# A change to a kernel

A Trainium2 kernel in Tile. Each change is traced through the code before it is run; then its result is given, and at the end why.

## The inputs

From the reference program:

~~~python
D_MODEL = 1024
BATCH = 1
SEQ = 512
DEPTH = 2
DEC_BATCH = 1
DEC_SEQ = 1024
PAST_LEN = 128
N_MIXERS = 2
N_A_LAYERS = (DEPTH + 1) // 2
N_B_LAYERS = DEPTH // 2
A_HEADS = 8
A_Q_LORA = 384
A_KV_LORA = 256
A_NOPE = 128
A_ROPE = 64
A_V = 128
A_WIDTH = A_HEADS * A_V
A_IN = A_Q_LORA + A_KV_LORA + A_ROPE + A_WIDTH
ROPE_THETA = 10000.0
Q_BLOCK = 128
B_WIDTH = 2 * D_MODEL
B_GROUPS = 8
B_GROUP_DIM = B_WIDTH // B_GROUPS
B_CHUNK = 128
B_IN = 3 * B_WIDTH
RMS_EPS = 1e-6
LN_EPS = 1e-5
kernel_name = "hybrid_mla_gmlp_encoder"
_first_inputs = setup_inputs
_narrow_inputs = setup_inputs
~~~

The reference program's inputs, by name, type and shape:

~~~text
x_prompt: float32 [1, 512, 1024]
x_sample: float32 [1, 1024, 1024]
norm_g: float32 [2, 1024]
final_g: float32 [1024]
a_w_in: float32 [1, 1024, 1728]
a_q_norm: float32 [1, 384]
a_kv_norm: float32 [1, 256]
a_w_q_up: float32 [1, 384, 1536]
a_w_kv_up: float32 [1, 256, 2048]
a_w_out: float32 [1, 1024, 1024]
b_w_in: float32 [1, 1024, 6144]
b_ln_g: float32 [1, 2048]
b_ln_b: float32 [1, 2048]
b_w_s: float32 [1, 8, 128, 128]
b_b_s: float32 [1, 8, 128]
b_w_out: float32 [1, 2048, 1024]
~~~

## The kernel

This version passes the check below. Parts that the changes do not touch are left out, as marked.

~~~python
from contextlib import ExitStack
import numpy as np
import concourse.bass as bass
import concourse.tile as tile
from concourse import mybir
from concourse.masks import make_identity
F32 = mybir.dt.float32
F32R = mybir.dt.float32r
AF = mybir.ActivationFunctionType
ALU = mybir.AluOpType
AX = mybir.AxisListType
D = 1024
KD = D // 128
TP, TS = 512, 1024
# ... lines 15 to 18 left out
C = 512
V_NG0, V_NG1, V_FG, V_QG, V_KVG, V_LG, V_LB = 0, 8, 16, 24, 27, 29, 45
N_VEC = 61
H = 384
# ... lines 23 to 25 left out
class Weights:
# ... lines 27 to 29 left out
        self.raw, self.made, self.parts = {}, {}, {}
        self.n_dma = self.n_split = 0
        self.ahead, self.dma_ahead = ahead, dma_ahead
    def _load(self, i):
        src = self.srcs[self.order[i]]
# ... lines 35 to 41 left out
        self.raw[i] = t, n
    def _split(self, i):
        made = self.made.pop(i, None)
        raw, n = made(*self.raw.pop(i, ())) if made else self.raw.pop(i)
# ... lines 46 to 69 left out
def trunk_kernel(tc, A):
# ... lines 71 to 74 left out
    def open_pool(name, side="left", **kw):
        es_p = ExitStack()
        p = es_p.enter_context(tc.tile_pool(
            name=name, bufs=1, side=side, reuse_waits="tile", **kw))
        opened[name] = es_p
        return p
    def close_pool(name):
        opened.pop(name).close()
# ... lines 83 to 90 left out
    for G in range(2):
# ... lines 92 to 100 left out
    def step(fn, *keys):
        prog.append((keys, fn))
    st = {}
    def mm_tile(name="mm"):
        return st["ps"].tile([128, C], F32, tag=st["mm"], bufs=4, name=name)
    def big_tile(name="big"):
        return st["ps"].tile([128, 2 * C], F32, tag="big", bufs=2, name=name)
    def tmp(name="tmp", dtype=F32):
        return st["tp"].tile([128, C], dtype, tag="tmp", bufs=5, name=name)
# ... lines 110 to 115 left out
    def split(hi, lo, src):
        act.copy(hi, src)
        dve.tensor_tensor(out=lo, in0=src, in1=hi.bitcast(F32), op=ALU.subtract)
# ... lines 119 to 134 left out
    def ones_mm(parts):
        ps = mm_tile("ps_n")
        pe.matmul(ps, st["onesr"], parts[0], start=True, stop=False)
        pe.matmul(ps, st["onesr"], parts[1], start=False, stop=True)
        return ps
    def norm_r(parts, n_feat, eps=RMS_EPS):
        ps = ones_mm(parts)
# ... lines 142 to 152 left out
        ps = mm_tile("ps_st")
# ... lines 154 to 159 left out
        ps = mm_tile("ps_bc")
# ... lines 161 to 164 left out
    def sq_acc(acc, src, first, on_dve=False):
# ... lines 166 to 177 left out
    def vec(i):
        return st["vec"][:, i:i + 1]
    def new_acc():
        return st["ap"].tile([128, C], F32, tag="acc", bufs=st["acc_n"], name="acc")
    def setup():
# ... lines 183 to 193 left out
        st["one"] = const.tile([128, 2], F32, name="one")
# ... lines 195 to 198 left out
        st["vec"] = const.tile([128, N_VEC], F32, name="vec")
# ... lines 200 to 202 left out
        for g in range(3):
            for k in range(KD):
                st["x1d", g, k] = st["dram"].tile([128, C], F32, name=f"x1_{g}_{k}")
# ... lines 206 to 210 left out
    class AIn:
# ... lines 212 to 231 left out
        def stats0(self, c):
            st["n0", self.b, c] = split_tmp(st.pop(("acc", self.b, c)))
# ... lines 234 to 239 left out
        def stats2(self, c):
            if self.b == "s":
                bc = bcast_rstd(st.pop(("r0", self.b, c)))
            else:
                bc = ones_mm(st.pop(("n1", self.b, c)))
# ... lines 245 to 252 left out
        def evac(self, f, c):
            b, n_ch = self.b, self.n_ch
            ps = st.pop(("aps", b, f, c))
            rbc = st["rbc", b, c]
            cc = slice(c * C, (c + 1) * C)
            if f < 5:
                if c == 0:
                    st["raw", b, f] = st["gp", b].tile(
                        [128, n_ch * C], F32, tag="g", bufs=8, name="raw")
                raw = st["raw", b, f][:, cc]
                dve.tensor_tensor(out=raw, in0=ps, in1=rbc, op=ALU.mult)
                first = f in (0, 3)
# ... lines 265 to 267 left out
            elif f == 5:
# ... lines 269 to 280 left out
                if c == 0:
                    for nm in ("krh", "krl"):
                        st[nm, b] = st["krp", b].tile([128, n_ch * C], F32R, name=nm)
# ... lines 284 to 299 left out
        def lat2(self, kv, c):
            b = self.b
            bc = (bcast_rstd if b == "s" else ones_mm)(st.pop(("l1", b, kv, c)))
            cc = slice(c * C, (c + 1) * C)
            for f in (3, 4) if kv else (0, 1, 2):
                raw = st["raw", b, f][:, cc]
# ... lines 306 to 312 left out
    def a_in_s():
        a = AIn("s", 2)
        def begin():
# ... lines 316 to 319 left out
            W = st["W"]
# ... lines 321 to 325 left out
        def mm_part(f, c, ks):
            wh, wl = st["w0"][f]
            ps = st["aps", "s", f, c]
            for k in ks:
                hh, hl = st["h", "s", k, c]
# ... lines 331 to 333 left out
        def k_step(k, c):
            def fn():
                if c == 0:
                    raw = st["W"].pool.tile([128, 384], F32, tag="w_raw", bufs=3, name="w0raw")
                    nc.sync.dma_start(out=raw, in_=A["wa0"][k])
                a.load_split(k, c, sq_on_dve=(c == 0))
                if c == 0:
                    for f in range(3):
                        split(st["w0"][f][0][:, ksl(k)], st["w0"][f][1][:, ksl(k)], raw[:, ksl(f)])
                if c == 1 and k == 0:
                    t = [big_tile(), big_tile()]
                    for f in range(3):
                        st["aps", "s", f, 1] = t[f // 2][:, (f % 2) * C:(f % 2 + 1) * C]
                if c == 0 or k < 4:
                    for f in range(3):
                        mm_part(f, c, [k])
                elif k == 7:
                    for f in range(3):
                        mm_part(f, c, range(4, 8))
# ... lines 353 to 383 left out
    def a_in_p(first):
# ... lines 385 to 388 left out
        prep = [begin] + [lambda k=k: a.load_split(k, 0) for k in range(KD)]
# ... lines 390 to 412 left out
    def attention(b, n_ch):
        T = n_ch * C
        nb = 8 if n_ch == 2 else 2
        nv = 2 * n_ch
        def begin():
            ap = st["at", b] = open_pool("att" + b)
            for nm in ("cos", "sin"):
                st[nm] = ap.tile([128, T], F32, name=nm)
                nc.sync.dma_start(out=st[nm], in_=A[nm][:, :T])
        def p_k(h, c):
            def fn():
                wh, wl = st["W"].get(("wh", h))
                ps = mm_tile()
                cc = slice(c * C, (c + 1) * C)
                mm3(ps, [(wh[:, ksl(3 + k)], wl[:, ksl(3 + k)],
                          st["lat", b, 3 + k][0][:, cc], st["lat", b, 3 + k][1][:, cc])
                         for k in range(2)])
                if c == 0:
                    st["k", h] = [st["at", b].tile([128, T], F32R, tag="k" + x, bufs=2, name="k" + x)
                                  for x in "hl"]
                split(st["k", h][0][:, cc], st["k", h][1][:, cc], ps)
            return fn, ("wh", h)
        def p_q(h, c):
            def fn():
                wh, wl = st["W"].get(("wh", h))
                ps = mm_tile()
                cc = slice(c * C, (c + 1) * C)
                mm3(ps, [(wh[:, ksl(k)], wl[:, ksl(k)],
                          st["lat", b, k][0][:, cc], st["lat", b, k][1][:, cc])
                         for k in range(3)])
                st["q", h, c] = [st["at", b].tile([128, C], F32R, tag="q" + x, bufs=2, name="q" + x)
                                 for x in "hl"]
                split(st["q", h, c][0], st["q", h, c][1], ps)
            return fn, ("wh", h)
        def p_qr(p, c):
            cc = slice(c * C, (c + 1) * C)
            def f1():
# ... lines 450 to 454 left out
                qx, qs = st["qx"], st["qs"] = tmp("qx"), tmp("qs")
                act.copy(qx, ps)
# ... lines 457 to 459 left out
            def f2():
                qx, qs = st["qx"], st["qs"]
                dve.tensor_tensor(out=qx, in0=qx, in1=st["cos"][:, cc], op=ALU.mult)
                dve.tensor_tensor(out=qs, in0=qs, in1=st["sin"][:, cc], op=ALU.mult)
            def f3():
                qr = st["qx"]
                dve.tensor_tensor(out=qr, in0=qr, in1=st["qs"], op=ALU.add)
                for e in range(2):
                    t = st["at", b].tile([128, C], F32R, tag="qr", bufs=2 + n_ch, name="qr")
                    s, o = 64 * e, 64 * (1 - e)
                    act.copy(t[s:s + 64], qr[s:s + 64])
                    dve.tensor_tensor(out=t[o:o + 64], in0=qr[s:s + 64],
                                      in1=t[s:s + 64].bitcast(F32), op=ALU.subtract)
                    st["qr", 2 * p + e, c] = t
            return [(f1, ("wp", p)), (f2,), (f3,)]
        def p_v(p, i):
            def fn():
                wh, wl = st["W"].get(("wp", p))
                ps = mm_tile()
                for e in range(2):
                    tt = ksl(2 * i + e)
                    mm3(ps[:, e * 256:(e + 1) * 256],
                        [(st["lat", b, 3 + k][0][:, tt], st["lat", b, 3 + k][1][:, tt],
                          wh[:, 384 + k * 256:640 + k * 256], wl[:, 384 + k * 256:640 + k * 256])
                         for k in range(2)])
                t = [st["at", b].tile([128, 2, 256], F32R, tag=f"v{x}{i}", bufs=1, name="v" + x)
                     for x in "hl"]
                split(t[0].rearrange("p a b -> p (a b)"), t[1].rearrange("p a b -> p (a b)"), ps)
                st["v", p, i] = t
            return fn, ("wp", p)
        def scores(i):
            h, blk = divmod(i, nb)
            s = big_tile("s")
            kh, kl = st["k", h]
            for j2 in range(2):
                qt, kc = (blk, j2) if n_ch == 2 else (2 * blk + j2, 0)
                c, o = divmod(qt, 4)
                o = ksl(o)
                cc = slice(kc * C, (kc + 1) * C)
# ... lines 499 to 501 left out
                for j, (l, r) in enumerate(terms):
# ... lines 503 to 506 left out
        def softmax1(i):
            s = st["s", i]
            sm = st["at", b].tile([128, 4, ns], F32, tag="sm", bufs=4, name="sm")
            dve.tensor_reduce(out=sm[:, 0, :], in_=s.rearrange("p (a b) -> p a b", a=ns),
                              axis=AX.X, op=ALU.max)
            dve.tensor_scalar(out=sm[:, 1, :], in0=sm[:, 0, :], scalar1=-SCALE, scalar2=None,
                              op0=ALU.mult)
            pt = st["at", b].tile([128, ns, T], F32, tag="p", bufs=2, name="p")
            for e in range(ns):
                act.activation(out=pt[:, e, :], in_=s[:, e * T:(e + 1) * T], func=AF.Exp,
                               scale=SCALE, bias=sm[:, 1, e:e + 1], accum_out=sm[:, 2, e:e + 1])
            st["p", i] = pt, sm
        def softmax2(i):
            pt, sm = st["p", i]
            dve.reciprocal(sm[:, 3, :], sm[:, 2, :])
            for e in range(ns):
                dve.tensor_scalar(out=pt[:, e, :], in0=pt[:, e, :], scalar1=sm[:, 3, e:e + 1],
                                  scalar2=None, op0=ALU.mult)
        def transp(i):
            pt = st.pop(("p", i))[0].rearrange("p a b -> p (a b)")
            out = []
            for hf in range(2):
                ps = mm_tile("pst")
                for j in range(4):
                    pe.transpose(ps[:, ksl(j)], pt[:, ksl(hf * 4 + j)], st["ident"])
                out.append(ps)
            st["pst", i] = out
        def transp_evac(i):
            for j2, ps in enumerate(st.pop(("pst", i))):
                hf, e = (j2, i % 2) if n_ch == 2 else (0, j2)
                if e == 0:
                    st["pt", hf] = [st["at", b].tile([128, 4, 256], F32R, tag=f"pt{x}{hf}", bufs=1,
                                                     name="pt" + x) for x in "hl"]
                hi, lo = (t[:, :, ksl(e)] for t in st["pt", hf])
                split(hi, lo, ps.rearrange("p (a b) -> p a b", a=4))
        def pv(ci):
            h, q2 = divmod(ci, 2 * n_ch)
            ps = mm_tile("o")[:, :256]
            oh = ksl(h % 2)
            mm3(ps, [(st["v", h // 2, kt // 2][0][:, kt % 2, oh],
                      st["v", h // 2, kt // 2][1][:, kt % 2, oh],
                      st["pt", kt // 4][0][:, kt % 4, :], st["pt", kt // 4][1][:, kt % 4, :])
                     for kt in range(4 * n_ch)])
            g = st["gate", b, h][:, q2 * 256:(q2 + 1) * 256]
            dve.tensor_tensor(out=g, in0=ps, in1=g, op=ALU.mult)
# ... lines 552 to 554 left out
        first = [(begin,)] + [p_k(0, c) for c in range(n_ch)] + [p_q(0, 0)] + p_qr(0, 0)
        first += [p_v(0, i) for i in range(nv)]
        for h in range(HEADS):
            p = h // 2
            nxt = h + 1 < HEADS
            if n_ch == 2:
                put(h, 0, p_q(h, 1))
                if h % 2 == 0:
# ... lines 563 to 565 left out
                    for i, f in enumerate(p_qr(p, 1)):
# ... lines 567 to 570 left out
                elif nxt:
# ... lines 572 to 574 left out
                    for i, f in enumerate(p_qr(p + 1, 0)):
                        put(h, 4 + i, f)
            else:
# ... lines 578 to 583 left out
                elif nxt:
# ... lines 585 to 588 left out
        def main(weave, filler):
            for i, f in weave:
                pieces.setdefault(i, []).append((f,))
            filler = list(filler)
            for i in range(n + 2):
                pc = pieces.get(i, [])
                if i >= n and filler:
                    step(*filler.pop(0))
# ... lines 597 to 605 left out
                elif n_ch == 2:
# ... lines 607 to 625 left out
            step(lambda: close_pool("att" + b))
        return first, main
    class AOut:
        def __init__(self, b, n_ch, g0):
            self.b, self.n_ch, self.g0 = b, n_ch, g0
        def split_go(self, h, c):
            t = [st["go_pool"].tile([128, C], F32R, name=f"go{x}{h}") for x in "hl"]
            cc = slice(c * C, (c + 1) * C)
            split(t[0], t[1], st["gate", self.b, h][:, cc])
            st["go", self.b, h, c] = t
        def out(self, f, c):
            g = self.g0 + c
            x = tmp("x")
# ... lines 639 to 641 left out
            mm3(ps, [(wh[:, ksl(k)], wl[:, ksl(k)], *st["go", self.b, k, c]) for k in range(KD)])
            dve.tensor_tensor(out=x, in0=ps, in1=x, op=ALU.add)
            nc.sync.dma_start(out=st["x1d", g, f], in_=x)
# ... lines 645 to 647 left out
        def stats0(self, c):
            g = self.g0 + c
            st["n1", g] = split_tmp(st.pop(("acc1", g)))
        def stats(self, c):
            g = self.g0 + c
            r = norm_r(st.pop(("n1", g)), D)
            pool_e.tensor_copy(st["r1"][:, 4 * g:4 * g + 4], r)
    def b_setup():
        bp = st["b2"] = open_pool("b2", side="right")
# ... lines 657 to 676 stand in the diff
            ones = tmp("ones")[:, :128]
            dve.memset(ones, 1.0)
            pe.matmul(rs, ones, st["wsT"][:, i * 4:(i + 1) * 4, :].rearrange("p a b -> p (a b)"),
                      start=True, stop=True)
            bs = tmp("bs")
            nc.sync.dma_start(out=bs, in_=A["bs"][:, i * C:(i + 1) * C].to_broadcast([128, C]))
            for j in range(8):
                d = 8 * i + j
                o = ksl(j // 2)
                dve.scalar_tensor_tensor(out=st["R"][:, d, :], in0=rs[:, o], scalar=vec(V_LB + d),
                                         in1=bs[:, o], op0=ALU.mult, op1=ALU.add)
        return fn
    def sums(o, x11, x12, x21, x22):
        for r, a, b, op in ((1, x21, x22, ALU.add), (0, o[1], x11, ALU.subtract),
                            (2, x11, x21, ALU.subtract), (3, x12, o[0], ALU.subtract)):
# ... lines 692 to 708 stand in the diff
        s, blk = AT[LEFT[i]]
        t = st["Sv", vu] if s else A["wv"][vu]
        return t[:, blk, kt:kt + 2, :].rearrange("p a b -> p (a b)")
    def bv_parts(G, q):
        hi, lo = st["W"].get(("bv", G, q // 2))
        o = slice(q % 2 * C, q % 2 * C + C)
        return hi[:, o], lo[:, o]
    def bu_src(G, n, j):
        w = A["wug"][n].rearrange("p a b -> p (a b)")
# ... lines 718 to 723 left out
        def m1(t, _):
            x = st["a", n, 1] = t
            o = [st["ws"].tile([128, 1024], F32, tag="su", bufs=4, name="su") for _ in range(2)]
            p = [t[:, h * C:(h + 1) * C] for t in o for h in range(2)]
            y = st.pop(("a", n, 0))
            sums(p, y[:, :C], y[:, C:], x[:, :C], x[:, C:])
            for h in range(2):
                nc.sync.dma_start(out=sd[:, h * 1024:(h + 1) * 1024], in_=o[h])
            st["su", n] = o[1]
# ... lines 733 to 735 left out
        if j == 2:
            return None, lambda: (st.pop(("su", n)), 1024)
        return None, lambda: (st.pop(("a", n, 1))[:, C:], C)
    PLACE = ((0, 0), (0, 1), (1, 0), (1, 1), (2, 0), (2, 1), (3, 0))
    def bu_key(G, n, i):
        return "bu", G, n, PLACE[i][0]
    def bu_parts(G, n, i):
# ... lines 743 to 748 stand in the diff
                r = st["r1"][:, 6 * G + 3 * h:6 * G + 3 * h + 3]
                dve.tensor_tensor(out=dg.rearrange("p (a b) -> p a b", a=3),
                                  in0=st["ident"].unsqueeze(1).to_broadcast([128, 3, 128]),
                                  in1=r.unsqueeze(2).to_broadcast([128, 3, 128]), op=ALU.mult)
                t = tmp("sh", F32R), tmp("sl", F32R)
                split(t[0][:, :H], t[1][:, :H], dg)
                st["n2", h] = t
            return fn
        def rb1(h):
            def fn():
                a, b = st.pop(("n2", h))
                ps = mm_tile("ps_n")
# ... lines 761 to 806 stand in the diff
    def bank(role):
        return st["ps"].tile([128, C], F32, tag="x" if role == "X" else "y", bufs=4, name=role)
    def chain3(ps, lhs, rhs, first, last):
        (lh, ll), (rh, rl) = lhs, rhs
        pe.matmul(ps, lh, rh, start=first, stop=False, skip_group_check=True)
        pe.matmul(ps, lh, rl, start=False, stop=False, skip_group_check=True)
        pe.matmul(ps, ll, rh, start=False, stop=last, skip_group_check=True)
    def gather(i, ps, keep, new, n, sink):
        X, Y, Z = (ps.get(r) for r in "XYZ")
        def held(src):
            t = new("t")[:, :n]
            act.copy(t, src[:, :n])
            return t
        if i == 0:
            keep["t1"] = held(X)
        elif i == 1:
            sink(0, 0, keep.pop("t1"), Y[:, :n])
        elif i == 2:
            keep["t2"] = held(X)
        elif i == 3:
            keep["t5"] = held(Z)
        elif i == 4:
            sink(1, 1, keep.pop("t5"), X[:, :n])
        elif i == 5:
            sink(0, 1, keep.pop("t2"), Z[:, :n])
        else:
            sink(1, 0, None, X[:, :n])
    def b_v(G):
        out = []
        for vu in range(2):
            banks = [{} for _ in range(3)]
            keeps = [{} for _ in range(3)]
            def sink_of(j, vu=vu):
                def sink(fi, th, held, ps):
                    tt, fc = 3 * th + j, 2 * vu + fi
# ... lines 842 to 844 left out
                    if held is not None:
                        dve.tensor_tensor(out=c, in0=ps, in1=held, op=ALU.add)
# ... lines 847 to 851 left out
            def new(_):
                return st["pv"].tile([128, C], F32, tag="t", bufs=4, name="t")
            for i in range(7):
                for k in range(4):
                    q = vu * PV + 4 * i + k
                    def fn(i=i, k=k, q=q, banks=banks, keeps=keeps, sink_of=sink_of, new=new):
                        w = bv_parts(G, q)
                        for j in range(3):
                            if k == 0 and i in (0, 1, 3):
                                banks[j][BANK[i]] = bank(BANK[i])
                            chain3(banks[j][BANK[i]], right(i, k, ksl(j)), w,
                                   k == 0 and i in (0, 1, 3), k == 3)
                        if k == 3:
                            for j in range(3):
# ... lines 866 to 879 stand in the diff
                nc.sync.dma_start(out=v, in_=st["v2d", G][:, :, p * 256:(p + 1) * 256])
                for tt in range(6):
                    dve.tensor_scalar(out=v[:, tt, :], in0=v[:, tt, :], scalar1=st["mv"][:, tt, 0:1],
                                      scalar2=st["mv"][:, tt, 3:4], op0=ALU.subtract, op1=ALU.mult)
                st["vin", p] = v
# ... lines 885 to 891 stand in the diff
                part = o[:, th * H:(th + 1) * H]
                if held is not None:
                    dve.tensor_tensor(out=part, in0=ps, in1=held, op=ALU.add)
                    if (fi, th) == (0, 1):
                        act.activation(out=o, in_=o, func=func)
                    elif fi:
                        act.activation(out=part, in_=part, func=func)
                else:
                    act.activation(out=part, in_=ps, func=func)
            for i in range(7):
                def fn(i=i):
                    wh, wl = bu_parts(G, n, i)
                    if i == 0:
                        for _ in range(2):
                            outs.append(st["pu"].tile([128, 2 * H], F32, tag="uo", bufs=6, name="uo"))
                    if i in (0, 1, 3):
                        banks[BANK[i]] = bank(BANK[i])
                    for k in range(4):
                        chain3(banks[BANK[i]][:, :H], (wh[:, ksl(k)], wl[:, ksl(k)]), right(i, k),
# ... lines 911 to 920 stand in the diff
                        pe.matmul(ps[:, ksl(j)], st["vin", p][:, 3 * h + j, ksl(e)], st["wsT"][:, p, :],
                                  start=True, stop=True)
                    dve.scalar_tensor_tensor(
                        out=sv[:, h * H:(h + 1) * H].rearrange("p (a b) -> p a b", a=3),
                        in0=ps[:, :H].rearrange("p (a b) -> p a b", a=3),
                        scalar=vec(V_LG + d),
                        in1=st["R"][:, d:d + 1, :].to_broadcast([128, 3, 128]),
                        op0=ALU.mult, op1=ALU.add)
                dve.tensor_tensor(out=u[e], in0=sv, in1=u[e], op=ALU.mult)
            return fn
        def end(p, u, g):
            def fn():
                for e in range(2):
                    dve.tensor_tensor(out=u[e], in0=u[e], in1=g[e], op=ALU.mult)
# ... lines 935 to 940 stand in the diff
            if p < 7:
# ... lines 942 to 950 stand in the diff
            while t0 < (g + 1) * C:
                G, o = divmod(t0, 2 * H)
# ... lines 953 to 961 stand in the diff
        ys = {}
        def fin0():
            st["f0"] = split_tmp(st.pop(("acc2", g)))
# ... lines 965 to 971 stand in the diff
                dve.scalar_tensor_tensor(out=y, in0=y, scalar=vec(V_FG + f), in1=bc,
                                         op0=ALU.mult, op1=ALU.mult)
                nc.sync.dma_start(out=A["y"][f][:, g * C + o.start:g * C + o.stop], in_=y)
        def half_norm(hf, sq):
            ps = mm_tile("ps_st")
            for j in range(2):
                js = ksl(2 * hf + j)
                pe.matmul(ps[:, j:j + 1], st["acc2", g][:, js], st["one"][:, 0:1],
                          start=True, stop=False)
                pe.matmul(ps[:, j:j + 1], sq[:, ksl(j)], st["one"][:, 0:1], start=False, stop=True)
# ... lines 982 to 984 left out
        def half_scale(hf):
            r = st.pop("hr")
# ... lines 987 to 990 left out
            scale_out(ps[:, :HC], slice(hf * HC, hf * HC + HC))
        def out(f, u, key, o):
            n = o.stop - o.start
            wh, wl = st["W"].get(key)
            if u == 0:
                st["ops", f] = mm_tile()
                st["xr", f] = tmp("xr")
                nc.sync.dma_start(out=st["xr", f][:, :n], in_=st["x1d", g, f][:, o])
# ... lines 999 to 1017 stand in the diff
                hf = o.start // HC
                if (f, hf) in ((6, 0), (7, 1)):
                    a = st["acc2", g][:, o]
                    pool_e.tensor_tensor(out=a, in0=a, in1=sq, op=ALU.add)
                else:
                    st["hsq"] = sq
        todo = [(f, "wbo", slice(0, C)) for f in range(KD)]
        if last:
            lo, hi = slice(0, HC), slice(HC, C)
            todo[6:] = [(6, "wbo", lo), (7, "wbo", lo), (7, "wbo", hi), (6, "wbo2", hi)]
        todo = [(i, *t, u) for i, t in enumerate(todo) for u in range(2)]
        todo[1], todo[2] = todo[2], todo[1]
        for i, f, nm, o, u in todo:
                key = (nm, f, u)
                step(lambda a=(f, u, key, o): out(*a), key)
                if i == 8:
                    step((lambda: half_norm(0, st["hsq"])) if u == 0 else lambda: half_scale(0))
                for e in extra[:1]:
                    step(e)
                extra = extra[1:]
# ... lines 1038 to 1044 stand in the diff
    a_in_s()
    first_s, main_s = attention("s", 2)
    first_p, main_p = attention("p", 1)
    steps(first_s)
    prep_p, mm_p = a_in_p(first_p)
    weave = [(57 + (0 if i == 0 else min(1 + (i - 1) * 6 // 8, 7)), f) for i, f in enumerate(prep_p)]
    main_s(weave, [mm_p[0], mm_p[2]])
    steps(mm_p[1:2] + mm_p[3:])
    out_s, out_p = AOut("s", 2, 0), AOut("p", 1, 2)
    def open_out0():
        close_pool("inp")
        st["go_pool"] = st["ap"] = open_pool("outs0", side="right")
        st["acc_n"] = 2
    step(open_out0)
    weave = [(2 + i, lambda i=i: out_s.split_go(i, 0)) for i in range(KD)]
    main_p(weave, [(lambda f=f: out_s.out(f, 0), ("wao", f)) for f in range(2)])
    def open_out1():
# ... lines 1062 to 1067 stand in the diff
    for f in range(KD):
# ... lines 1069 to 1074 stand in the diff
                step(lambda: st.update(go_pool=st["op"]))
# ... lines 1076 to 1145 stand in the diff
            pass
    seq, live = [], []
    inst = {}
    prog2 = []
    for keys, fn in prog:
        ks = []
        for k in keys:
            if k not in live:
                live.append(k)
                if len(live) > 4:
                    live.pop(0)
# ... lines 1157 to 1159 left out
        prog2.append((ks, fn))
# ... lines 1161 to 1163 left out
    for keys, fn in prog2:
        if "W" in st:
            W = st["W"]
# ... lines 1167 to 1171 left out
        fn()
    for name in list(opened)[::-1]:
        close_pool(name)
# ... lines 1175 to 1181 left out
def _layout(I):
    def kp(w):
        return w.reshape(-1, 128, w.shape[-1]).transpose(1, 0, 2)
    def flat(a):
        return a.reshape(a.shape[:-2] + (-1,))
    A = {}
    A["xs"] = I["x_sample"][0].T.reshape(KD, 128, TS)
    A["xp"] = I["x_prompt"][0].T.reshape(KD, 128, TP)
# ... lines 1190 to 1192 left out
    A["wa0"] = np.ascontiguousarray(kp(wi[:, :384]).transpose(1, 0, 2))
    A["wa"] = np.stack([flat(kp(wi[:, f * 128:(f + 1) * 128])) for f in range(14)])
    wq = I["a_w_q_up"][0].reshape(384, HEADS, 192)
    wkv = I["a_w_kv_up"][0].reshape(256, HEADS, 256)
    A["wh"] = np.stack([np.concatenate([flat(kp(wq[:, h, :128])), flat(kp(wkv[:, h, :128]))], -1)
                        for h in range(HEADS)])
    A["wp"] = np.stack([np.concatenate(
# ... lines 1200 to 1203 left out
    A["wao"] = np.stack([flat(kp(wo[:, f * 128:(f + 1) * 128])) for f in range(8)])
    wb = I["b_w_in"][0]
    def blocks(w):
        n = w.shape[-1] // 2
        return w.reshape(2, 4, 128, 2, n).transpose(2, 3, 0, 1, 4).reshape(128, 4, 4, n)
    A["wv"] = np.stack([blocks(wb[:, 2048 + c * 1024:2048 + (c + 1) * 1024]) for c in range(2)])
    A["wug"] = np.stack([flat(blocks(wb[:, c + p * 256:c + (p + 1) * 256]))
                         for p in range(8) for c in (0, 4096)])
    wo = I["b_w_out"][0]
    A["wbo"] = np.stack([np.stack([
        flat(kp(wo[u * 1024:(u + 1) * 1024, f * 128:(f + 1) * 128])) for u in range(2)])
        for f in range(8)])
    A["wst"] = I["b_w_s"][0].transpose(2, 0, 1)
    A["bs"] = I["b_b_s"][0].reshape(1, 1024)
    A["vec"] = np.concatenate([v.reshape(-1, 128).T for v in (
        I["norm_g"][0], I["norm_g"][1], I["final_g"], I["a_q_norm"][0], I["a_kv_norm"][0],
        I["b_ln_g"][0], I["b_ln_b"][0])], 1)
    A["cos"], A["sin"] = _tables()
    return {k: np.ascontiguousarray(v) for k, v in A.items()}
def kernel(**inputs):
# ... lines 1224 to 1227 left out
    A = {k: nc.dram_tensor(k, a.shape, mybir.dt.from_np(a.dtype), kind="ExternalInput").ap()
         for k, a in arrays.items()}
    A["y"] = nc.dram_tensor("y", (KD, 128, TS + TP), F32, kind="ExternalOutput").ap()
    with tile.TileContext(nc) as tc:
        trunk_kernel(tc, A)
# ... lines 1233 to 1235 left out
~~~

## The check

Each version is built for the chip and then run in the instruction-level simulator with its race detector on. The run must end, and the outputs must be finite and agree with the reference within bounds. A version can fail by a data race, a semaphore race, a deadlock, NaN or inf, wrong values, a read of memory that it has not written, or a refusal by the build. The simulator fills memory that was never written with NaN and refuses most reads of bytes that still belong to an earlier tile. Tile gives a tile its slot at its first write; tiles of one tag take their slots in the order in which the code first writes them, while other ready work may be reordered; a deadlock over slots is found when the kernel is built. The race detector takes semaphore waits and drains, with what follows from them, as order. Queue order serves between TensorE's matmuls and transposes, except in the row-tile case below; on another engine it does not order a compute instruction's write after an earlier compute instruction's read, whatever the distance. It also counts as data races, when nothing orders them, two engines on one PSUM bank and 32-partition quadrant, reads included; two matmuls from different row tiles of one tiling mode into one bank and quadrant; and two Pool instructions in which different Q7 cores both read or both write the same 16 partitions, the cores being counted from each operand's start partition. A wait on an engine's compute instruction covers its earlier compute instructions. Most reads of SBUF or PSUM bytes last written under another tensor's name are refused, padding included.

## Change 1, to the kernel above

~~~diff
--- before.py
+++ after.py
@@ -657,20 +657,21 @@
         st["wsT"] = bp.tile([128, 8, 128], F32, name="wsT")
         nc.sync.dma_start(out=st["wsT"], in_=A["wst"])
         st["R"] = bp.tile([128, 16, 128], F32, name="R")
+        st["mv"] = bp.tile([128, 16, 4], F32, name="mv")
         st["h2a"] = open_pool("h2a", side="right")
-        st["ws"] = open_pool("ws", side="right")
         st["hq"] = open_pool("hq", side="right")
+    def b_dram():
         dp = st["dram"]
         for vu in range(2):
             st["Sv", vu] = dp.tile([128, 4, 4, C], F32, name=f"sv{vu}")
         for i in range(16):
             st["Su", i] = dp.tile([128, 4, C], F32, name=f"su{i}")
+        for k in range(KD):
+            st["yd", k] = dp.tile([128, C], F32, name=f"yd{k}")
         for G in range(2):
             st["v2d", G] = dp.tile([128, 6, 2048], F32, name=f"v2d{G}")
             for d in range(16):
                 st["sd", G, d] = dp.tile([128, 2 * H], F32, name=f"sd{G}_{d}")
-            for k in range(4):
-                st["gbd", G, k] = dp.tile([128, 3 * H], F32, name=f"gbd{G}_{k}")
     def b_bias(i):
         def fn():
             rs = mm_tile("rs")
@@ -692,17 +693,17 @@
             dve.tensor_tensor(out=o[r], in0=a, in1=b, op=op)
     def w_sums(u):
         def fn():
-            vu, kt = divmod(u, 4)
-            raw, sm = ([st["ws"].tile([128, 2, C], F32, tag="su", bufs=4, name=nm) for _ in range(2)]
-                       for nm in ("ws_raw", "ws_sum"))
-            for h in range(2):
-                nc.sync.dma_start(out=raw[h], in_=A["wv"][vu][:, 2 * h:2 * h + 2, kt, :])
-            sums([sm[r // 2][:, r % 2] for r in range(4)], *(raw[b // 2][:, b % 2] for b in range(4)))
-            for h in range(2):
-                nc.sync.dma_start(out=st["Sv", vu][:, 2 * h:2 * h + 2, kt, :], in_=sm[h])
+            vu, kt, hf = u // 8, u // 2 % 4, u % 2
+            o = slice(hf * 256, hf * 256 + 256)
+            t = st["ws"].tile([128, 4, 256], F32, tag="ws", bufs=2, name="ws")
+            nc.sync.dma_start(out=t, in_=A["wv"][vu][:, :, kt, o])
+            for r, a, b, op in ((3, 2, 3, ALU.add), (2, 0, 2, ALU.subtract),
+                                (0, 3, 0, ALU.subtract), (1, 1, 0, ALU.subtract)):
+                dve.tensor_tensor(out=t[:, r, :], in0=t[:, a, :], in1=t[:, b, :], op=op)
+            nc.sync.dma_start(out=st["Sv", vu][:, :, kt, o], in_=t)
         return fn
     AT = {"A11": (0, 0), "A12": (0, 1), "A22": (0, 3),
-          "S2": (1, 0), "S1": (1, 1), "S3": (1, 2), "S4": (1, 3)}
+          "S2": (1, 0), "S4": (1, 1), "S3": (1, 2), "S1": (1, 3)}
     def bv_src(n):
         vu, j = divmod(2 * n, PV)
         i, kt = divmod(j, 4)
@@ -743,6 +744,19 @@
         o = slice(PLACE[i][1] * C, PLACE[i][1] * C + C)
         return [t[:, o] for t in st["W"].get(bu_key(G, n, i))]
     def b_prep(G):
+        Q = {}
+        def load():
+            for k in range(4):
+                Q[k] = st["hq"].tile([128, 4, H], F32, name=f"hQ{k}")
+                for j in range(2):
+                    t0, t1 = 2 * H * G, 2 * H * (G + 1)
+                    while t0 < t1:
+                        g, o = divmod(t0, C)
+                        h, q = divmod(t0 - 2 * H * G, H)
+                        n = min(C - o, H - q, t1 - t0)
+                        nc.sync.dma_start(out=Q[k][:, j + 2 * h, q:q + n],
+                                          in_=st["x1d", g, k + 4 * j][:, o:o + n])
+                        t0 += n
         def rb0(h):
             def fn():
                 dg = tmp("dg")[:, :H]
@@ -761,46 +775,54 @@
                 pe.matmul(ps[:, :H], st["onesr"], a[:, :H], start=True, stop=False)
                 pe.matmul(ps[:, :H], st["onesr"], b[:, :H], start=False, stop=True)
                 if h == 0:
-                    st["rbc1"] = st["hq"].tile([128, 2 * H], F32, tag="rbc", bufs=1, name="rbc")
-                act.copy(st["rbc1"][:, h * H:(h + 1) * H], ps[:, :H])
+                    st["rbc1"] = st["hq"].tile([128, 2, H], F32, name="rbc")
+                act.copy(st["rbc1"][:, h, :], ps[:, :H])
             return fn
-        def one(k):
-            def fn():
-                Q = st["hq"].tile([128, 7, H], F32, tag="hQ", bufs=1, name="hQ")
+        def split_to(k, dst, j, src):
+            n = src.shape[1]
+            hl = [t[:, j * H:(j + n) * H].rearrange("p (a b) -> p a b", a=n) for t in st[dst, k]]
+            split(hl[0], hl[1], src)
+        def first(k):
+            def fn():
+                q = Q[k]
                 for j in range(2):
-                    x = st["hq"].tile([128, 2 * H], F32, tag="hx", bufs=1, name="hx")
-                    t0 = 2 * H * G
-                    while t0 < 2 * H * (G + 1):
-                        g, o = divmod(t0, C)
-                        n = min(C - o, 2 * H * (G + 1) - t0)
-                        nc.sync.dma_start(out=x[:, t0 - 2 * H * G:t0 - 2 * H * G + n],
-                                          in_=st["x1d", g, k + 4 * j][:, o:o + n])
-                        t0 += n
                     dve.scalar_tensor_tensor(
-                        out=Q[:, j:j + 5:4, :], in0=x.rearrange("p (a b) -> p a b", a=2),
-                        scalar=vec(V_NG1 + k + 4 * j),
-                        in1=st["rbc1"].rearrange("p (a b) -> p a b", a=2),
+                        out=q[:, j:j + 3:2, :], in0=q[:, j:j + 3:2, :],
+                        scalar=vec(V_NG1 + k + 4 * j), in1=st["rbc1"],
                         op0=ALU.mult, op1=ALU.mult)
-                for o, a, b in ((3, 4, 0), (2, 5, 3), (4, 5, 4), (6, 1, 2)):
-                    dve.tensor_tensor(out=Q[:, o, :], in0=Q[:, a, :], in1=Q[:, b, :], op=ALU.subtract)
-                nc.sync.dma_start(out=st["gbd", G, k], in_=Q[:, 4:7, :].rearrange("p a b -> p (a b)"))
-                hl = [st["h2a"].tile([128, 4 * H], F32R, tag=f"ga{e}{k}", bufs=1, name="ga" + e)
-                      for e in "hl"]
-                split(hl[0], hl[1], Q[:, 0:4, :].rearrange("p a b -> p (a b)"))
-                st["ga", k] = hl
+                st["ga", k] = [st["h2a"].tile([128, 4 * H], F32R, tag=f"ga{e}{k}", bufs=1, name="ga" + e)
+                               for e in "hl"]
+                split_to(k, "ga", 0, q[:, 0:2, :])
             return fn
-        return [rb0(0), rb0(1), rb1(0), rb1(1)] + [one(k) for k in range(4)]
-    def b_prep2(G):
-        def one(k):
-            def fn():
-                x = st["h2b"].tile([128, 3 * H], F32, tag="gbx", bufs=1, name="gbx")
-                nc.sync.dma_start(out=x, in_=st["gbd", G, k])
-                hl = [st["h2b"].tile([128, 3 * H], F32R, tag=f"gb{e}{k}", bufs=1, name="gb" + e)
-                      for e in "hl"]
-                split(hl[0], hl[1], x)
-                st["gb", k] = hl
+        def second(k):
+            def fn():
+                q = Q[k]
+                dve.tensor_tensor(out=q[:, 2, :], in0=q[:, 3, :], in1=q[:, 2, :], op=ALU.subtract)
+                dve.tensor_tensor(out=q[:, 0, :], in0=q[:, 2, :], in1=q[:, 0, :], op=ALU.add)
+                split_to(k, "ga", 2, q[:, 0:1, :])
             return fn
-        return [one(k) for k in range(4)]
+        def third(k):
+            def fn():
+                q = Q[k]
+                x = tmp("t1")[:, :H].unsqueeze(1)
+                dve.tensor_tensor(out=x, in0=q[:, 3:4, :], in1=q[:, 0:1, :], op=ALU.subtract)
+                split_to(k, "ga", 3, x)
+            return fn
+        def fourth(k):
+            def fn():
+                q = Q[k]
+                st["gb", k] = [st["h2b"].tile([128, 3 * H], F32R, tag=f"gb{e}{k}", bufs=1, name="gb" + e)
+                               for e in "hl"]
+                split_to(k, "gb", 0, q[:, 2:4, :])
+            return fn
+        def fifth(k):
+            def fn():
+                q = Q[k]
+                dve.tensor_tensor(out=q[:, 1, :], in0=q[:, 1, :], in1=q[:, 0, :], op=ALU.subtract)
+                split_to(k, "gb", 2, q[:, 1:2, :])
+            return fn
+        return [load] + [rb0(0), rb0(1), rb1(0), rb1(1)], [
+            [f(k) for k in range(4)] for f in (first, second, third, fourth, fifth)]
     def right(i, k, o=slice(0, H)):
         t, j = (st["ga", k], i) if i < 4 else (st["gb", k], i - 4)
         return [a[:, j * H + o.start:j * H + o.stop] for a in t]
@@ -866,14 +888,14 @@
                                 gather(i, banks[j], keeps[j], new, C, sink_of(j))
                     out.append((fn, ("bv", G, q // 2)))
         def norm():
-            mv = st["mv"] = st["b2"].tile([128, 8, 4], F32, tag="mv", bufs=1, name="mv")
+            mv = st["mv"]
             for tt in range(6):
                 dve.bn_aggr(out=mv[:, tt, 0:2], in_=st.pop(("bn", tt)).rearrange("p a b -> p (a b)"))
             dve.tensor_scalar(out=mv[:, :6, 2], in0=mv[:, :6, 1], scalar1=LN_EPS, scalar2=None, op0=ALU.add)
             pool_e.tensor_tensor(out=mv[:, :6, 3], in0=mv[:, :6, 2], in1=st["mhalf"], op=ALU.pow)
         out.append((norm,))
         return out
-    def b_ug(G):
+    def b_ug(G, early):
         def load_v(p):
             def fn():
                 v = st["pu"].tile([128, 6, 256], F32, tag="vin", bufs=2, name="vin")
@@ -885,7 +907,7 @@
             return fn
         def new(_):
             return st["pu"].tile([128, H], F32, tag="t", bufs=4, name="t")
-        def unit(n, func, outs):
+        def unit(n, func, outs, woven=()):
             banks, keep = {}, {}
             def sink(fi, th, held, ps):
                 o = outs[fi]
@@ -911,10 +933,14 @@
                                k == 0 and i in (0, 1, 3), k == 3)
                     gather(i, banks, keep, new, H, sink)
                 step(fn, bu_key(G, n, i))
+                for s in woven[i:i + 1]:
+                    step(s)
+        def new_sv():
+            return st["pu"].tile([128, 2 * H], F32, tag="sv", bufs=2, name="sv")
         def mix(p, u, e):
             def fn():
                 d = 2 * p + e
-                sv = st["pu"].tile([128, 2 * H], F32, tag="sv", bufs=2, name="sv")
+                sv = st.pop("sv0", None) or new_sv()
                 for h in range(2):
                     ps = bank("sv")
                     for j in range(3):
@@ -935,6 +961,7 @@
                     nc.sync.dma_start(out=st["sd", G, 2 * p + e], in_=u[e])
             return fn
         step(load_v(0))
+        step(lambda: st.update(sv0=new_sv()))
         for p in range(8):
             u, g = [], []
             unit(2 * p, AF.Gelu, u)
@@ -942,9 +969,9 @@
                 step(load_v(p + 1))
             for e in range(2):
                 step(mix(p, u, e))
-            unit(2 * p + 1, AF.Silu, g)
+            unit(2 * p + 1, AF.Silu, g, early if p == 7 else ())
             step(end(p, u, g))
-    def s_load(g, d):
+    def s_load(g, d, pre=0):
         def fn():
             x = tmp("s")
             t0 = g * C
@@ -953,9 +980,11 @@
                 n = min(2 * H - o, (g + 1) * C - t0)
                 nc.sync.dma_start(out=x[:, t0 - g * C:t0 - g * C + n], in_=st["sd", G, d][:, o:o + n])
                 t0 += n
-            hl = [st["po"].tile([128, C], F32R, tag=f"s{e}{d}", bufs=1, name="s" + e) for e in "hl"]
+            hl = [st["pre"].tile([128, C], F32R, name=f"s{e}{d}") if d < pre else
+                  st["po"].tile([128, C], F32R, tag="s" + e, bufs=24 if g else 15, name="s" + e)
+                  for e in "hl"]
             split(hl[0], hl[1], x)
-            st["sf", d] = hl
+            st["sf", g, d] = hl
         return fn
     def b_out(g, extra, last):
         HC = C // 2
@@ -965,7 +994,18 @@
         def fin1():
             st["fr"] = norm_d(norm_r(st.pop("f0"), D))
         def fin2():
-            scale_out(ones_mm(st.pop("fr")), slice(0, C))
+            bc = ones_mm(st.pop("fr"))
+            if g == 0:
+                st["bc0"] = st["hq"].tile([128, C], F32, name="bc0")
+                act.copy(st["bc0"], bc)
+            else:
+                scale_out(bc, slice(0, C))
+        def fin3(f):
+            y = tmp("y")
+            nc.sync.dma_start(out=y, in_=st["yd", f])
+            dve.scalar_tensor_tensor(out=y, in0=y, scalar=vec(V_FG + f), in1=st["bc0"],
+                                     op0=ALU.mult, op1=ALU.mult)
+            nc.sync.dma_start(out=A["y"][f][:, :C], in_=y)
         def scale_out(bc, o):
             for f in range(KD):
                 y = ys[f // 4][:, f % 4, o]
@@ -999,19 +1039,24 @@
             ps = st["ops", f][:, :n]
             for kk in range(KD):
                 k = 8 * u + kk
-                sh, sl = (t[:, o] for t in st["sf", k])
+                sh, sl = (t[:, o] for t in st["sf", g, k])
                 pe.matmul(ps, wh[:, ksl(kk)], sh, start=(k == 0), stop=False)
                 pe.matmul(ps, wh[:, ksl(kk)], sl, start=False, stop=False)
                 pe.matmul(ps, wl[:, ksl(kk)], sh, start=False, stop=(k == 15))
             if u == 1:
-                if f // 4 not in ys:
-                    ys[f // 4] = st["po"].tile([128, 4, C], F32, tag="y", bufs=min(g, 1) * 2 + 2, name="y")
-                y = ys[f // 4][:, f % 4, o]
+                if g == 0:
+                    y = tmp("y")
+                elif f // 4 not in ys:
+                    ys[f // 4] = st["po"].tile([128, 4, C], F32, tag="y", bufs=4, name="y")
+                if g:
+                    y = ys[f // 4][:, f % 4, o]
                 dve.tensor_tensor(out=y, in0=ps, in1=st["xr", f][:, :n], op=ALU.add)
                 if f == 0:
                     st["acc2", g] = new_acc()
                 if n == C:
                     sq_acc(st["acc2", g], y, f == 0)
+                    if g == 0:
+                        nc.sync.dma_start(out=st["yd", f], in_=y)
                     return
                 sq = tmp("sq")[:, :n]
                 act.activation(out=sq, in_=y, func=AF.Square)
@@ -1038,7 +1083,7 @@
         if last:
             step(lambda: half_norm(1, st["hsq"]))
             step(lambda: half_scale(1))
-        return fin0, fin1, fin2
+        return [fin0, fin1, fin2] + [lambda f=f: fin3(f) for f in range(KD if g == 0 else 0)]
     def steps(lst):
         for s in lst:
             step(*s)
@@ -1062,6 +1107,9 @@
         close_pool("latp")
         st["op"] = open_pool("outp")
         st["go_pool"] = open_pool("outs1")
+        st["ws"] = open_pool("ws")
+        b_dram()
+    sums_v = [w_sums(u) for u in range(16)]
     step(open_out1)
     for h in range(KD):
         step(lambda h=h: out_s.split_go(h, 1))
@@ -1069,6 +1117,9 @@
         for c in range(2):
             if f > 1 or c:
                 step(lambda f=f, c=c: out_s.out(f, c), ("wao", f))
+                for _ in range(2 if f in (3, 4) and c else 1):
+                    if sums_v:
+                        step(sums_v.pop(0))
             if f == 7:
                 step(lambda: out_s.stats0(0)) if c == 0 else step(lambda: out_s.stats(0))
             if f == 2 and c == 0:
@@ -1076,70 +1127,81 @@
             if f > 1 and c or f > 5:
                 step(lambda i=(f - 2 if c else f): out_p.split_go(i, 0))
     def end_out_s():
+        close_pool("ws")
         close_pool("outs1")
-        st["ap"] = st["op"]
     step(end_out_s)
-    prep = [b_setup, b_bias(0), b_bias(1)] + b_prep(0) + [w_sums(i) for i in range(4)]
+    step(lambda: out_s.stats0(1))
+    def open_prep():
+        close_pool("outs0")
+        close_pool("gates")
+        b_setup()
+        st["ap"], st["acc_n"] = st["hq"], 1
+    step(open_prep)
+    head, kinds = b_prep(0)
+    rest = sum(kinds[1:], [])
+    woven = [[lambda: out_s.stats(1), head[0]], head[1:3], head[3:5]] + [[f] for f in kinds[0]] + [rest[:2]]
     for f in range(KD):
         step(lambda f=f: out_p.out(f, 0), ("wao", f))
-        if f == 0:
-            step(lambda: out_s.stats0(1))
-        if f == 1:
-            step(lambda: out_s.stats(1))
-            step(lambda: (close_pool("outs0"), close_pool("gates")))
-        for _ in range(3 if f else 0):
-            if prep:
-                step(prep.pop(0))
-    for f in prep:
-        step(f)
-    step(lambda: out_p.stats0(0))
-    step(lambda: out_p.stats(0))
+        for s in woven[f]:
+            step(s)
+    rest = rest[2:]
     def open_b():
-        close_pool("hq")
         close_pool("outp")
         close_pool("gatep")
         close_pool("psum")
         st["ps"], st["mm"] = open_pool("psumb", space=bass.MemoryType.PSUM), "y"
     def open_in():
-        st["h2b"] = open_pool("h2b", side="right")
+        st["pre"] = open_pool("pre")
+        st["h2b"] = open_pool("h2b")
         st["pv"] = open_pool("pv")
     def open_ug(G):
         close_pool("pv")
         st["pu"] = open_pool("pu")
+    def open_su(G):
+        close_pool("hq")
+        if G == 0:
+            st["ws"] = open_pool("ws", side="right")
     def open_out(G):
         close_pool("pu")
         close_pool("h2b")
         if G == 0:
             close_pool("ws")
-        st["po"] = st["ap"] = open_pool("po")
-        st["acc_n"] = 1 + G
-        if G == 0:
-            st["hq"] = open_pool("hq2", side="right")
+            st["hq"] = open_pool("hq", side="right")
+        else:
+            close_pool("h2a")
+            close_pool("b2")
+        st["po"] = open_pool("po")
+        st["ap"], st["acc_n"] = st["po"] if G else st["hq"], 1 + G
     def close_out():
-        close_pool("hq2")
         close_pool("po")
+        close_pool("pre")
     step(open_b)
-    todo_w = list(range(4, 8))
+    late = {1: lambda: out_p.stats0(0), 5: lambda: out_p.stats(0), 33: b_bias(0), 37: b_bias(1)}
     for G in range(2):
         step(open_in)
-        v, prep2 = b_v(G), b_prep2(G)
-        for i, s in enumerate(v):
+        for i, s in enumerate(b_v(G)):
             step(*s)
-            if i % 4 == 3 and prep2:
-                step(prep2.pop(0))
-            if G == 0 and i % 4 == 1 and todo_w:
-                step(w_sums(todo_w.pop(0)))
+            if rest:
+                step(rest.pop(0))
+            if i in late:
+                step(late[i])
+            if i == 30:
+                step(lambda G=G: open_su(G))
         step(lambda G=G: open_ug(G))
-        b_ug(G)
+        npre = (1, 3)[G]
+        b_ug(G, [s_load(G, d, npre) for d in range(npre)])
         step(lambda G=G: open_out(G))
-        for g in ((0,), (1, 2))[G]:
-            for d in range(16):
-                step(s_load(g, d))
-            fin = b_out(g, b_prep(1) if g == 0 else (list(fin) if g == 2 else []), g == 2)
-            if g == 0:
-                for f in fin:
-                    step(f)
-                step(close_out)
+        for d in range(npre, 16):
+            step(s_load(G, d, npre))
+        if G == 0:
+            head, kinds = b_prep(1)
+            fin = b_out(0, head + sum(kinds[:3], []), False)
+            rest = sum(kinds[3:], [])
+            step(close_out)
+            late = {2 + 2 * i: f for i, f in enumerate(fin)}
+        else:
+            fin = b_out(1, [s_load(2, d) for d in range(16)], False)
+            b_out(2, fin, True)
     order = []
     for keys, _ in prog:
         for k in keys:
~~~

### Trace

1. Hunks in order.
- b_setup/b_dram: `mv` becomes one [128,16,4] tile in `b2`, the DRAM tiles move to `b_dram`, `yd` is added, `gbd` goes, and `ws` is no longer opened here.
- w_sums/AT: in-place sums in one [128,4,256] tile (tag "ws", bufs 2), 16 units, AT renumbered.
- b_prep: `load`, four `rb` steps, five kinds of four steps; tiles Q[k] (hQ0..3), `rbc`, `ga{e}{k}`, `gb{e}{k}`. b_prep2 goes.
- norm: uses the fixed `mv`.
- b_ug: takes `early` steps, allocates the first `sv` ahead.
- s_load: `pre` pool for d < pre, otherwise tags "sh"/"sl" with 15 or 24 slots; key becomes `st["sf", g, d]`.
- b_out: `y` of g=0 goes to tmp and DRAM `yd`; `bc0` and `fin3` are added; it returns a list.
- Driver: pools reordered, `rest`, `late`, `open_su`, `npre` and the `extra` lists rewired.

2. w_sums. The host layout `transpose(2, 3, 0, 1, 4)` gives blocks 0..3 = x11, x12, x21, x22 in the argument order of `sums`. The old values were S1=x21+x22, S2=S1-x11, S3=x11-x21, S4=x12-S2. The new ones are t3=t2+t3=S1, then t2=t0-t2=S3, t0=t3-t0=S2, t1=t1-t0=S4. AT now says S2:0, S4:1, S3:2, S1:3, which agrees. Unit u covers vu=u//8, kt=u//2%4, half u%2, so 0..15 covers all of Sv. Driver calls: f=2 gives one (c=1), f=3 and f=4 give 1+2 each, f=5,6,7 give 2 each: 1+6+6=13. With f=0 and 1, c=1 as well, 15. Is the last one lost? At f>1 c=0 and c=1 both step; f=0,1 only c=1. So f=0:1, f=1:1, f=2:2, f=3:3, f=4:3, f=5,6,7:2 each, total 16. The first sum of 13 miscounted f=2; 16 closes it.

3. Arithmetic of b_prep. Q loads with index `j + 2 * h`: q0,q1 are feature halves 0,1 for token half 0, q2,q3 for token half 1. The old Q had inputs at slots 0,1,4,5: a0=q0, a1=q1, a4=q2, a5=q3. Old: Q3=a4-a0, Q2=a5-Q3, Q4=a5-a4, Q6=a1-Q2 (ga slices 0..3 = a0,a1,Q2,Q3; gb = Q4,a5,Q6). New `second`: q2=q3-q2=Q4, q0=q2+q0=a5-a4+a0=Q2, to ga slice 2. `third`: q3-q0=a5-Q2=Q3, to ga slice 3. `fourth`: q2,q3 = Q4,a5, to gb 0,1. `fifth`: q1-q0=Q6, to gb 2. The values agree.

4. Timing in G=0. head has 5 steps, kinds[0] four, and `rest[:2]` two; woven has 1+2+4+1=8 entries, one per f. The remaining 14 of `rest` run after b_v steps 0..13: second(2), second(3) at 0,1; third at 2..5; fourth at 6..9; fifth at 10..13. `right(2, k)` is first read at step 8, `right(3, k)` at 12, `right(4, k)` at 16, `right(6, k)` at 24. Each write is traced before its read. open_su closes `hq` after step 30, when Q is finished. No fault in G=0.

5. Timing in G=1. The call is `b_out(0, head + sum(kinds[:3], []), False)`. The list is 5 head steps (load, rb0 twice, rb1 twice) plus first, second and third, 4 each: 17 steps. Does b_out place all 17? With last False, `todo = [(f, "wbo", slice(0, C)) for f in range(KD)]` has 8 entries, times u in range(2) gives 16 trips. Each trip does `for e in extra[:1]: step(e)` then `extra = extra[1:]`. Trip 0 places load, trips 1..4 the rb steps, trips 5..8 first(0..3), trips 9..12 second(0..3), trips 13,14,15 third(0),third(1),third(2). third(3) remains in `extra`.

6. Is the remainder flushed afterwards? The lines after the loop are shown in full by the hunk at 1038: `if last:`, two steps, then the return. Nothing steps the leftover. In the i == 8 branch only a half_norm or half_scale is added, and i reaches 8 only for the last group. Does the driver replay it? `rest = sum(kinds[3:], [])` holds fourth and fifth only. So third(3) of G=1 never runs. The old list had 8 entries and fitted in 16 trips.

7. What reads those bytes? In G=1, first(3) makes a new `ga{e}3` pair (tag bufs=1, in `h2a`) and writes slices 0,1; second(3) writes slice 2. Slice 3, elements 1152..1535 per partition, is written only by third(3). b_v(1), at q=4*3+3=15 (i=3, k=3), calls `right(i, k, ksl(j))`, and `right` takes `a[:, j * H + o.start:...]` with j=3 of `st["ga", 3]`: exactly those elements. The slot's previous occupant is the G=0 tile, whose slice 3 was written by third(3) of G=0. The matmul in `chain3` therefore reads bytes that still belong to the earlier tile, which the simulator refuses. b_ug(1) would read them again at i=3.

8. Other places: `extra` for g=1 is 16 s_loads in 16 trips, none lost; for g=2, 3 fin steps in 20 trips (10 entries times 2). `fin` of g=0 is 11 steps at b_v steps 2..22, before `hq`, which holds `bc0` and acc, closes at 30.

9. Could the slots of "sh" and "sl" deadlock earlier? g=0: 15 tiles in 15 slots. g=1: 13 tiles, then 16 of g=2 in 24 slots. s_load(2,11) is the first to wait, for g=1 d=3, last read by out(7, u=0), trip 14. s_load(2,11..15) need d=3..7, all released by trip 14. That matmul needs an output bank and s tiles already written, not tmp slots. No cycle is seen in the printed lines; the weight split's own pools are left out.

10. PSUM during late steps: in G=0, stats0 and stats after steps 1 and 5, b_bias after 33 and 37; tag "y" has 4 slots, b_v holds at most three (Y, then Z from i=3), leaving one. In G=1, fin1 and fin2 after steps 4 and 6 likewise precede Z at step 12. DMA never touches PSUM.

11. Pool nesting: left pre, h2b, pv/pu, then po after pu and h2b close; right b2, h2a, hq, then ws after hq closes, and hq again after ws. Both nest. The `mv` tile is in b2, closed only in open_out(1), after its last use in load_v. Early s_load in G=0 reads sd for d=0, and d=0..2 in G=1, each stored at an earlier p. Space totals cannot be formed from the printed lines.

12. Weighing: the dropped third(3) is fixed by the program list, 17 steps against 16 trips, and holds on every schedule. Its values would be stale G=0 activations, but the read is refused before any output is compared. The forecast is a refused read of another tile's bytes in b_v of G=1.

Verdict before the run: it reads memory that it has not written, or goes out of bounds (chance of passing: 3 in 100).

### Result

The version read memory that it had not written, or went out of bounds.

~~~text
RuntimeError: Attempt to read data for sbuf tensor gah_12415 (id: 1664) accessed memory that's potentially conflicting with
  - gah_8559 (line 793, 
~~~

## Trying a fix

Steps 5 to 7 found it: `gah_12415` is likely the G=1 `ga` high tile and `gah_8559` the earlier one in its slot; the message is cut after line 793. `third(3)` needs a place before `b_v(1)` reads slice 3, and `rest` has room.

~~~diff
--- before.py
+++ after.py
@@ -1196,6 +1196,6 @@
         if G == 0:
             head, kinds = b_prep(1)
-            fin = b_out(0, head + sum(kinds[:3], []), False)
-            rest = sum(kinds[3:], [])
+            fin = b_out(0, head + sum(kinds[:3], [])[:-1], False)
+            rest = kinds[2][3:] + sum(kinds[3:], [])
             step(close_out)
             late = {2 + 2 * i: f for i, f in enumerate(fin)}
~~~

The 16 trips now hold 5 + 11 steps, and `rest` holds 9, run after steps 0 to 8 of `b_v(1)`. `third(3)` follows step 0, before the read at step 15; `fourth` ends at step 4, before step 16, and `fifth` at step 8, before step 24. No tile is added and `hq` stays open past step 30. The remaining risk is a fault hidden later, in the second group or in the early `s_load` steps, which the first run never reached. Chance of passing: 86 in 100.

The patched version passed the check.

Line 793 of the changed file is the line `st["ga", k] = [st["h2a"].tile(...` in `first(k)`, so `gah` is the high tile of a `ga` pair. The run confirms that `third(3)` is traced early enough; it was not run on a chip. The patch cures the fault: every slice is written, and only one step moves from `b_out(0, ...)` into `b_v(1)`. By the code, flushing `extra` after the loop would also mend it (not run). The forecast's "which the first run never reached" is false of G=0's early `s_load` (`npre` 1), traced in `b_ug(0, ...)`, before `b_v(1)`.

## Why change 1 failed

The deciding rule comes from the stated check: most reads of bytes last written under another tensor's name are refused, and this matmul's read is one of them. Before the change, each `one(k)` wrote all four slices of its pair in one `split`, and the list of 8 entries fitted in 16 trips. By the code a chip would be harmed too (not run): it would multiply G=0's slice 3 in place of G=1's.

The trace in hindsight. The forecast was right. Steps 5 to 7 decided it and hold. Step 2 first counted 13 and 15 sums, and corrected itself to 16 within the step. The patched version passed the check, which settles there the doubts of steps 9 to 11 on slots, PSUM banks and pool nesting; step 9 had left the weight split's pools open, and step 11 the space totals. The trace named no second fault, and none showed.

To carry over. When a change lengthens a list of steps that a loop consumes one per trip and nothing flushes afterwards, count the entries against the trips, and look for the first read of what the dropped step would have written.
